# A change to a kernel

A Trainium2 kernel in raw Bass. Each change is traced through the code before it is run; then its result is given, and at the end why.

## The inputs

From the reference program:

~~~python
D_MODEL = 1024
BATCH = 1
SEQ = 256
DEPTH = 2
F32 = jnp.float32
PLE_DIM = 256
EPS = 1e-6
NEG = -1e30
TINY = 1e-30
SSD_W = D_MODEL
SSD_HEAD_DIM = 64
SSD_H = SSD_W // SSD_HEAD_DIM
SSD_G = 2
SSD_HG = SSD_H // SSD_G
SSD_N = 128
SSD_CONV = 5
SSD_XBC = SSD_W + 2 * SSD_G * SSD_N
SSD_CHUNK = 64
HG_W = D_MODEL
HG_HEAD_DIM = 128
HG_H = HG_W // HG_HEAD_DIM
HG_CHUNK = 16
ML_W = D_MODEL
ML_HEAD_DIM = 128
ML_H = ML_W // ML_HEAD_DIM
ML_CHUNK = 64
N_BRANCH = 3
D_FF = 2816
FFN_CONV = 3
IN_SIZES = (SSD_W, SSD_XBC, 2 * SSD_H,
            HG_W, 2 * HG_W, HG_W, HG_W,
            ML_W, ML_W, ML_W, 2 * ML_H, 2 * ML_H, ML_W,
            N_BRANCH * D_MODEL)
N_IN = sum(IN_SIZES)
DEPTH_2 = 1
MIX_WIDTH = D_MODEL
ATTN_WIDTH = MIX_WIDTH // 2
POOL_WIDTH = MIX_WIDTH - ATTN_WIDTH
N_DIFF_HEADS = 4
DIFF_HEAD_DIM = ATTN_WIDTH // (2 * N_DIFF_HEADS)
DIFF_VALUE_DIM = 2 * DIFF_HEAD_DIM
ROT_DIM = DIFF_HEAD_DIM // 4
ROPE_THETA = 500000.0
Q_BLOCK = 128
TOP_K_IN_GROUP = 2
def setup_inputs(seed=0):
    out = dict(first_inputs(seed))
    for name, value in second_inputs(seed + 1).items():
        if name != "x":
            out[name + "_2"] = value
    return out
def setup_inputs(seed=0):
    import zlib
    import numpy as np
    out = dict(_drawn_inputs(seed))
    spreads = {}
    factors = {'ssd_d': 6.849,
     'ssd_norm_g': 3.826,
     'hg_lb_raw': 5.278,
     'hg_norm_g': 6.539,
     'ml_i_bias': 8.0,
     'ml_norm_g': 7.413,
     'norm_ffn_g': 2.998,
     'ffn_conv_b': 3.005,
     'norm1_g_2': 8.0,
     'lambda_q1_2': 8.0,
     'lambda_k1_2': 8.0,
     'lambda_q2_2': 3.501,
     'lambda_k2_2': 8.0,
     'subln_g_2': 8.0,
     'pool_scale_2': 4.29,
     'norm2_g_2': 6.824,
     'b_router_group_2': 8.0,
     'b_router_expert_2': 8.0,
     'final_g_2': 2.957}
    for name, (base, spread) in spreads.items():
        noise = np.random.default_rng([zlib.crc32(name.encode()), seed]).standard_normal(out[name].shape)
        drawn = base * np.exp(spread * noise) if base else spread * noise
        out[name] = jnp.asarray(drawn.astype(out[name].dtype))
    for name, factor in factors.items():
        out[name] = (out[name] * factor).astype(out[name].dtype)
    return out
~~~

## The kernel

This version passes the check below. Parts that the changes do not touch are left out, as marked.

~~~python
from contextlib import ExitStack
import numpy as np
import concourse.bass as bass
from concourse import mybir
F32 = mybir.dt.float32
U32 = mybir.dt.uint32
F32R = mybir.dt.float32r
I32 = mybir.dt.int32
ONE_BITS = 0x3F800000
ALU = mybir.AluOpType
ACT = mybir.ActivationFunctionType
AX_X = mybir.AxisListType.X
P = 128
D = 1024
S = 256
KC = D // P
# ... lines 17 to 23 left out
SSD_CONV, FFN_CONV = 5, 3
FF = 2816
HG_DELAY = 1
FC = FF // P
UC = 2 * P
UNIT = KC * UC
RING = 4
ERING = 12
E_EARLY = 5
GBANKS = 3
# ... lines 34 to 58 left out
POS = {n: at for at, n in enumerate(ORDER)}
def bank_uses():
    use, out = 0, {}
# ... lines 62 to 93 left out
CON = {}
# ... lines 95 to 99 left out
NCON = _at
# ... lines 101 to 179 left out
    def __init__(self, sem, per_layer, credit=0):
        self.sem, self.per, self.credit = sem, per_layer, credit
    def at(self, lay, n):
        return lay * self.per + (self.credit + n)
class Steps:
    def __init__(self, eng, sem):
        self.eng, self.sem, self.n = eng, sem, 0
    def done(self, ins):
        ins.then_inc(self.sem, 1)
        self.n += 1
    def wait(self, back=0):
        self.eng.wait_ge(self.sem, self.n - back)
def program(nc, stream, par_d, con_d, x_d, par2_d, con2_d, out, upto=None):
    ctx = ExitStack()
    with ctx:
# ... lines 195 to 198 left out
        with nc.sbuf_tensor("ring", [P, RING, UNIT], F32) as ring, nc.sbuf_tensor("arena", [P, 130, S], F32) as arena:
            pass
        ring_r = sb("ring_r", [P, RING, UNIT], F32R)
        as_r, at = {}, 0
# ... lines 203 to 208 left out
        with nc.sbuf_tensor("u", [P, KC, S], F32) as u:
# ... lines 210 to 212 left out
        con = sb("con", [P, NCON])
        rows = sb("rows", [96, S])
# ... lines 215 to 238 left out
        Z, XBC, XTOK, CB = 0, 8, 20, 28
# ... lines 240 to 242 left out
        HF, HQ, HV, HG, HK, HVT = 42, 58, 66, 74, 82, 98
        HE = (8, 16)
        HATT, HSMALL = 24, 41
        MQ, MK, MO, MERGED = 106, 114, 66, 122
        MVT, ME, MA, HSUM, GH, GM = 32, (51, 54), (82, 85), 98, 88, 8
        HID, FT, PLE, PLG = 8, (98, 100), 42, 50
        WHI, UHI, HIDHI = (58, 66, 74), 82, 102
# ... lines 250 to 261 left out
        banks = [ctx.enter_context(nc.psum_tensor(f"bank{i}", [P, 512], F32)) for i in range(8)]
        G, A = banks[:GBANKS], banks[GBANKS:]
        E4 = G + [A[4]]
        ident = con[:, CON["ident"]:CON["ident"] + P]
        ones = con[:, CON["ones"]:CON["ones"] + P]
# ... lines 267 to 302 left out
        landed = [sem(f"weights_landed{i}") for i in range(RING)]
# ... lines 304 to 307 left out
        dve_step, act_step, eps_set = sem("dve_step"), sem("act_step"), sem("eps_set")
        unit_done = signal("unit_done", UNITS)
# ... lines 310 to 390 left out
        ple_cp = signal("ple_copied", 1)
# ... lines 392 to 406 left out
        gate_ok, hide_ok, y2_fin = sem("expert_gate"), sem("expert_hidden"), sem("x_final")
# ... lines 408 to 504 left out
        sched += [("products", gh), ("products", gh + 1), ("mlA", 0), ("mlA", 1), ("split", gh + 2), ("read", gh),
                  ("xsplit", (1, range(4))), ("hi", gh + 3), ("read", gh + 1)]
# ... lines 507 to 532 left out
        sched += [("hi", bh + 3), ("xhi", (3, range(2))), ("mlcentre", 1), ("mlprime", 0), ("products", bh + 2), ("read", bh + 1),
# ... lines 534 to 538 left out
        sched += [("unit", out_), ("split", out_ + 3), ("unit", out_ + 1), ("square", 0), ("split", up), ("unit", out_ + 2),
                  ("square", 1), ("unit", out_ + 3), ("square", 2), ("square", 3), ("norm", 1), ("parts", 1), ("split", up + 1), ("unit", OF["ple"])]
# ... lines 541 to 549 left out
        for at, n in enumerate(tail):
# ... lines 551 to 581 left out
        @block.sync
        def _(sp):
            total = n_units if upto and not second else B2 + MOE
            sp.dma_start(con[:, 0:2 * P], con_d[:, 0:2 * P]).then_inc(con_in, 16)
# ... lines 586 to 592 stand in the diff
                for r in range(RING):
                    sp.wait_ge(unit_done.sem, i * RING + (r - RING + 1))
                    sp.dma_start(ring[:, r, :], stream[i * RING + r]).then_inc(landed[r], 16)
            for n in range(looped * RING, total):
                sp.wait_ge(unit_done.sem, n - RING + 1)
                sp.dma_start(ring[:, n % RING, :], stream[n]).then_inc(landed[n % RING], 16)
                early = n - B2 - 5
                if second and 0 <= early < E_EARLY:
                    sp.wait_ge(h_new.sem, h_new.at(DEPTH, 0))
                    sp.dma_start(e_slot(early), stream[B2 + MOE + early]).then_inc(e_landed[early], 16)
            if second:
                for n in range(E_EARLY, ERING):
                    free = n - E_EARLY + WOUT2 + 1 if n < 8 else ROUTER - 1 if n < 11 else ROUTER
                    sp.wait_ge(unit_done.sem, B2 + free + 1)
                    sp.dma_start(e_slot(n), stream[B2 + MOE + n]).then_inc(e_landed[n], 16)
                with sp.Fori(1, EXPERTS * 6 // ERING) as i:
                    for r in range(ERING):
                        sp.wait_ge(unit_done.sem, i * ERING + (B2 + MOE + r - ERING + 1))
                        sp.dma_start(e_slot(r), stream[i * ERING + (B2 + MOE + r)]).then_inc(e_landed[r], 16)
            if not upto or upto == "dense":
                for n in range(2):
                    sp.wait_ge(y2_fin, 5 + n)
                    sp.dma_start(out[:, n * 4 * S:(n + 1) * 4 * S], flat(4 * n, 4)).then_inc(stored, 16)
                sp.wait_ge(stored, 32)
        @block.gpsimd
        def _(pool):
# ... lines 619 to 646 left out
        def _(pe):
            RHS = {"bs": Z}
# ... lines 649 to 652 left out
            def unit(lay, n):
# ... lines 654 to 657 left out
                else:
                    pe.wait_ge(landed[POS[n] % RING], 16 * (lay * (UNITS // RING) + POS[n] // RING + 1))
# ... lines 660 to 662 left out
                slot = ring[:, POS[n] % RING, :]
                if kind == "down" and n < OF["down"] + 3:
                    pe.wait_ge(hlo_ok.sem, hlo_ok.at(lay, (8, 16, 22)[sub]))
                if kind == "ple":
                    pe.wait_ge(ym_fin.sem, ym_fin.at(lay, 4))
                    w = slot.rearrange("p (k m) -> p k m", k=2)
# ... lines 669 to 676 left out
                bank = G[use % GBANKS]
                if sub == 0 and kind not in ("hi", "mv") and (lay or use >= GBANKS):
                    f = freed[use % GBANKS]
                    pe.wait_ge(f.sem, f.at(lay, use // GBANKS))
# ... lines 681 to 686 stand in the diff
                elif kind == "hi":
                    late = (n - OF["hi"]) % 2
                    whi, wlo = (x.rearrange("p (k m) -> p k m", k=4) for x in (high(n), ring_r[:, POS[n] % RING, :]))
                    uhi, ulo = chunks_r(UHI, KC), chunks_r(ULO1, KC)
                    for i in range(T):
# ... lines 692 to 694 left out
                        for part, (xx, wx) in enumerate(((uhi, whi), (ulo, whi), (uhi, wlo))):
                            if part == 2 and i == 0:
                                pe.wait_ge(wlo_ok.sem, wlo_ok.at(lay, NTH_SPLIT[n] + 1))
                            for k in range(4):
                                mm = pe.matmul(G[use % GBANKS][:, :], xx[:, 4 * late + k, i * P:(i + 1) * P], wx[:, k, :],
                                               start=(not late and part == k == 0), stop=(late == 1 and part == 2 and k == 3),
                                               skip_group_check=True)
                elif kind == "mv":
                    late = (n - OF["mv"]) % 2
                    wt = slot.rearrange("p (k m) -> p k m", k=4)
                    for i in range(T):
# ... lines 706 to 708 left out
                        for k in range(4):
                            mm = pe.matmul(G[use % GBANKS][:, :], u[:, 4 * late + k, i * P:(i + 1) * P], wt[:, k, :],
                                           start=(not late and k == 0), stop=(late == 1 and k == 3), skip_group_check=True)
                elif n in NTH_SPLIT:
# ... lines 713 to 731 left out
                    if first is not None:
                        late = LATE.get(n, KC)
                        for k0, k1 in ((0, late), (late, KC)):
                            for part, ww in enumerate((whi, wlo)):
                                if part == 1 and k0 < k1:
                                    pe.wait_ge(wlo_ok.sem, wlo_ok.at(lay, NTH_SPLIT[n] + 1))
                                for c in range(2):
                                    for k in range(k0, k1):
                                        if part == c == 0 and k % 2 == 0:
                                            pe.wait_ge(uhi_ok.sem, uhi_ok.at(lay, 4 * first + k // 2 + 1))
                                        pe.matmul(bank[:, c * S:(c + 1) * S], ww[:, k, c * P:(c + 1) * P], yhi[k] if xhi is None else xhi[:, k, :],
                                                  start=(c == part == k == 0), stop=False, skip_group_check=True)
                        pe.wait_ge(ulo_ok.sem, ulo_ok.at(lay, first + 1))
                        for c in range(2):
                            for k in range(KC):
                                mm = pe.matmul(bank[:, c * S:(c + 1) * S], whi[:, k, c * P:(c + 1) * P], xlo[:, k, :],
                                               start=False, stop=(k == KC - 1), skip_group_check=True)
                        mm.then_inc(unit_done.sem, 1)
                        return
                    for c in range(2):
                        for part, xx in enumerate((xhi, xlo)):
                            for k in range(ks):
                                pe.matmul(bank[:, c * S:(c + 1) * S], whi[:, k, c * P:(c + 1) * P], yhi[k] if xx is None else xx[:, k, :],
                                          start=(sub == 0 and c == part == k == 0), stop=False, skip_group_check=True)
                    pe.wait_ge(wlo_ok.sem, wlo_ok.at(lay, NTH_SPLIT[n] + 1))
                    for c in range(2):
                        for k in range(ks):
                            mm = pe.matmul(bank[:, c * S:(c + 1) * S], wlo[:, k, c * P:(c + 1) * P], yhi[k] if xhi is None else xhi[:, k, :],
                                           start=False, stop=(end and k == ks - 1), skip_group_check=True)
# ... lines 761 to 766 left out
            def ada_products(w, m, b):
                for k in range(2):
                    for g in range(4):
                        mm = pe.matmul(G[b][32 * g:32 * g + 32, m * UC:(m + 1) * UC],
                                       mod[:, 64 + 2 * g + k:65 + 2 * g + k].broadcast_to([P, 32]), w[:, 2 * g + k, :],
                                       start=(k == 0), stop=(k == 1))
                mm.then_inc(unit_done.sem, 1)
            def ada_columns(n, b, at):
                pe.wait_ge(ada_cp, n + 1)
                for c in range(4):
                    for g in QUARTERS:
# ... lines 778 to 783 stand in the diff
                    mm = pe.matmul(A[4][:, 0:S], ones, arena[:, SQ + c, :], start=(c == 0), stop=(c == KC - 1))
                if j == 3:
                    mm.then_inc(ss_ready.sem, 1)
            def turn(src, done, lay, wait):
                for q in range(4):
# ... lines 789 to 792 left out
            def item(kind, k, lay):
                if kind in ("unit", "products"):
                    unit(lay, k)
                elif kind == "ada":
# ... lines 797 to 800 left out
                        pe.wait_ge(freed[use % GBANKS].sem, freed[use % GBANKS].at(lay, use // GBANKS))
                    for m in range(2):
                        at = POS[ADA1 + 2 * k + m]
                        pe.wait_ge(landed[at % RING], 16 * (lay * (UNITS // RING) + at // RING + 1))
                        ada_products(ring[:, at % RING, :].rearrange("p (k m) -> p k m", k=KC), m, use % GBANKS)
# ... lines 806 to 815 stand in the diff
                        pe.transpose(A[3][:, i * P:i * P + 96], rows[0:96, i * P:(i + 1) * P], ident[0:96, 0:96])
                        mm = pe.transpose(A[3][:, i * P + 96:(i + 1) * P], dtr[0:32, i * P:(i + 1) * P], ident[0:32, 0:32])
                    mm.then_inc(rowsT.sem, 1)
                elif kind == "rows2":
                    pe.wait_ge(con_rest, 16)
                    pe.wait_ge(tok_ok.sem, tok_ok.at(lay, 1))
                    tri = ("fw", "bw")
                    for i in range(T):
                        for d, src, dst in ((0, 0, 0), (1, 16, 16), (0, 64, 32), (1, 72, 40)):
                            n = 16 if src < 64 else 8
                            for j in range(T):
                                for g in QUARTERS:
                                    at = j * S + i * P + g
                                    mm = pe.matmul(A[2][g:g + 32, i * 48 + dst:i * 48 + dst + n], cn(tri[d], at, at + 32),
                                                   tok[:, j, src:src + n], start=(j == 0), stop=(j == T - 1),
                                                   skip_group_check=True)
# ... lines 832 to 876 left out
                elif kind == "ssd_norm":
                    pe.wait_ge(ysq.sem, ysq.at(lay, 1))
                    for g in range(2):
                        for c in range(4):
                            mm = pe.matmul(A[0][:, g * S:(g + 1) * S], ones, arena[:, XBC + 4 * g + c, :],
                                           start=(c == 0), stop=(c == 3))
                    mm.then_inc(yss.sem, 1)
                elif kind == "hgB":
# ... lines 885 to 888 left out
                    elif k == 0:
# ... lines 890 to 892 left out
                        pe.wait_ge(*evac(lay, last("hi")))
                        pe.wait_ge(*evac(lay, last("hi") - 1))
# ... lines 895 to 934 left out
                elif kind == "hnorm":
                    pe.wait_ge(hsq.sem, hsq.at(lay, 1))
                    for c in range(KC):
                        mm = pe.matmul(A[c // 2][:, c % 2 * S:c % 2 * S + S], ones, arena[:, HE[0] + c, :],
                                       start=True, stop=True)
                    mm.then_inc(hss.sem, 1)
                elif kind == "mlB":
                    if k:
                        pe.wait_ge(matt.sem, matt.at(lay, k))
                    else:
                        pe.wait_ge(hrs.sem, hrs.at(lay, 4))
                        pe.wait_ge(ones_ok.sem, ones_ok.at(lay, 1))
                        for n in (last("mv") - 1, last("mv")):
# ... lines 948 to 952 left out
                elif kind == "mlC":
# ... lines 954 to 957 left out
                    for t, d, parts in ((0, 0, ((0, 0),)), (0, 1, ((256, 0), (512, 1))),
                                        (1, 0, ((128, 0), (384, 1))), (1, 1, ((640, 1),))):
                        for n, (at, i) in enumerate(parts):
                            mm = pe.matmul(A[3 + t][:, d * 129:(d + 1) * 129], w[:, at:at + P], mvtok[:, i, k, :],
                                           start=(n == 0), stop=(n == len(parts) - 1))
                    mm.then_inc(mnum.sem, 1)
                elif kind == "mlturn":
                    pe.wait_ge(mhn.sem, mhn.at(lay, k + 1))
                    for q in (2 * k, 2 * k + 1):
                        for a in range(2):
                            for i in range(T):
                                mm = pe.transpose(A[q][:, a * S + i * P:a * S + (i + 1) * P], hsum[:, i, 2 * q + a, :], ident)
# ... lines 970 to 975 stand in the diff
                pe.wait_ge(*landed2(m))
                pe.wait_ge(freed[b].sem, before)
                w = ring[:, m % RING, :].rearrange("p (k m) -> p k m", k=KC)
                for c in range(2):
                    for k in range(KC):
                        if m == WIN_AT[0] and c == 0:
                            pe.wait_ge(u_ready.sem, u_ready.at(DEPTH, KC + k + 1))
                        mm = pe.matmul(G[b][:, c * S:(c + 1) * S], w[:, k, c * P:(c + 1) * P], x[:, k, :],
# ... lines 984 to 991 left out
            def ada_pair(n):
                b, before = PAIR_BANK[n]
                pe.wait_ge(freed[b].sem, before)
                for m in range(2):
                    at = PAIR_AT[n] + m
                    pe.wait_ge(*landed2(at))
                    ada_products(ring[:, at % RING, :].rearrange("p (k m) -> p k m", k=KC), m, b)
# ... lines 999 to 1039 left out
            def values(hd):
# ... lines 1041 to 1043 left out
                for j in range(T):
                    mm = pe.matmul(G[2][:, hd % 2 * S:hd % 2 * S + S], v2tok[:, j, hd * P:(hd + 1) * P],
# ... lines 1046 to 1057 left out
            def out_products(n, ks, first, last):
                m = WOUT2 + n
                if first:
                    pe.wait_ge(*landed2(m))
                    if n < 2:
                        pe.wait_ge(freed[n].sem, UB2 + 5)
                    else:
                        pe.wait_ge(sc_exp, 12)
                w = ring[:, m % RING, :].rearrange("p (k m) -> p k m", k=KC)
                for c in range(2):
                    for k in ks:
                        mm = pe.matmul(OUT_BANK[n][:, c * S:(c + 1) * S], w[:, k, c * P:(c + 1) * P], arena[:, O2 + k, :],
                                       start=(first and c == 0 and k == ks[0]), stop=(last and k == ks[-1]), skip_group_check=True)
                if last:
                    mm.then_inc(unit_done.sem, 1)
            pool, heads = range(4, KC), range(4)
            pe.wait_ge(lam_in, 1)
            pe.matmul(A[3][:, 0:2], con[0:64, CON["ones"]:CON["ones"] + P], small[0:64, 0:2], start=True, stop=True)\
                .then_inc(lam_mm, 1)
            ada_pair(0)
            norm2(2)
# ... lines 1079 to 1084 stand in the diff
            ada_pair(1)
            win(4)
            rope_turn(2)
            ada_cols2(1)
# ... lines 1089 to 1115 left out
            out_products(0, pool, True, False)
            turn_weights(2)
            out_products(1, pool, True, False)
            values(2)
# ... lines 1120 to 1137 stand in the diff
            w = ring[:, ROUTER % RING, :].rearrange("p (k m) -> p k m", k=KC)
            for i in range(T):
                o = A[0][:, i * 64:i * 64 + 36]
                for k in range(KC):
                    if i == 0:
                        pe.wait_ge(u_ready.sem, u_ready.at(DEPTH, 2 * KC + k + 1))
                    for g in QUARTERS:
                        pe.matmul(o[g:g + 32], u[:, k, i * P + g:i * P + g + 32], w[:, k, 0:36], start=(k == 0), stop=False,
                                  skip_group_check=True)
                mm = pe.matmul(o, con[0:1, CON["ones"]:CON["ones"] + P], p2("b_route", 0, 36)[0:1], start=False, stop=True,
                               skip_group_check=True)
            mm.then_inc(unit_done.sem, 1)
            for q in range(4):
# ... lines 1151 to 1156 stand in the diff
                for j in range(T):
                    for g in QUARTERS:
                        pe.matmul(A[0][g:g + 32, 256 + 32 * i:288 + 32 * i], cn("fw", j * S + i * P + g, j * S + i * P + g + 32),
                                  member[:, j], start=(j == 0), stop=(j == T - 1), skip_group_check=True)
            for j in range(T):
                for g in QUARTERS:
# ... lines 1163 to 1168 stand in the diff
                pe.matmul(A[4][:, 0:S], ones[0:32, :], arena[0:32, ROW, :], start=True, stop=True).then_inc(wb_mm, 1)
            def dense():
                pe.wait_ge(utT_cp, 4)
                moe_units((0, 0), 0, None, False)
# ... lines 1173 to 1184 left out
            def pick_tokens(q):
# ... lines 1186 to 1188 left out
                for c in range(KC):
                    for i in range(T):
                        for g in QUARTERS:
                            mm = pe.matmul(G[1][g:g + 32, c * 2 * SLOTS:(c + 1) * 2 * SLOTS],
                                           utok[:, i, c * P + g:c * P + g + 32], pick2[:, i, :],
                                           start=(i == 0), stop=(i == T - 1), skip_group_check=True)
                mm.then_inc(x_mm, 1)
            def slot_gate_up(i, c):
# ... lines 1197 to 1202 left out
                for j in range(4):
# ... lines 1204 to 1206 left out
                    for k in range(2):
                        for g in QUARTERS:
                            mm = pe.matmul(G[0][g:g + 32, 0:S], xe[:, 2 * j + k, a * SLOTS:(a + 1) * SLOTS],
                                           w[:, k, g * 8:g * 8 + S], start=(j == k == 0), stop=(j == 3 and k == 1),
                                           skip_group_check=True)
# ... lines 1212 to 1227 left out
            def slot_down(i, c):
# ... lines 1229 to 1232 left out
                for j in range(2):
# ... lines 1234 to 1236 left out
                    for k in range(2):
                        for g in QUARTERS:
                            mm = pe.matmul(G[2][g:g + 32, 0:S], hte[:, k, j, :],
                                           w[:, k, g * 8:g * 8 + S], start=(j == k == 0), stop=(j == 1 and k == 1),
                                           skip_group_check=True)
                    mm.then_inc(unit_done.sem, 1)
            def slot_sum(i, c):
# ... lines 1244 to 1247 left out
                for n in range(2):
                    for g in QUARTERS:
                        row = slice(g, g + 32)
                        mm = pe.matmul(A[g // 32][:, n * S:n * S + S], flat(YE, 1)[row, n * P:(n + 1) * P],
                                       arena[row, WNOW[c % 2], :], start=(start and n == 0), stop=False, skip_group_check=True)
# ... lines 1253 to 1283 left out
            def moe_units(first, e_gate, e_down, start):
# ... lines 1285 to 1291 left out
                for j in range(4) if e_gate is not None else ():
# ... lines 1293 to 1295 left out
                    for b in range(4):
                        for c in range(2):
                            for k in range(2):
                                mm = pe.matmul(E4[b][:, c * S:(c + 1) * S], w[:, k, c * 512 + b * P:c * 512 + (b + 1) * P],
                                               u[:, 2 * j + k, :], start=(j == c == k == 0), stop=(j == 3 and k == 1),
                                               skip_group_check=True)
# ... lines 1302 to 1307 left out
                for j in range(2):
# ... lines 1309 to 1311 left out
                    for ch in range(KC):
                        for k in range(2):
                            mm = pe.matmul(A[ch // 2][:, ch % 2 * S:ch % 2 * S + S], w[:, k, ch * P:(ch + 1) * P],
                                           arena[:, HIDE[par_e] + 2 * j + k, :],
                                           start=(start and ch % 2 == 0 and j == k == 0),
                                           stop=False, skip_group_check=True)
                    mm.then_inc(unit_done.sem, 1)
                    n += 1
            pe.wait_ge(path_ok, 1)
            some_over = pe.value_load(path[0:1, 0:1].bitcast(I32), min_val=0, max_val=ONE_BITS)
            with pe.If(some_over == 0):
# ... lines 1323 to 1328 stand in the diff
            st = Steps(act, act_step)
            def unit(lay, n):
                kind, j = KINDS[n], n - OF[KINDS[n]]
                j = j // 2 if kind in ("gs", "bs") else j
                if kind in ("bs", "bh", "bm", "out", "down") or kind in ("hi", "mv") and j % 2 == 0:
                    return
                act.wait_ge(unit_done.sem, unit_done.at(lay, POS[n] + 1))
                if kind == "hi":
                    for i in range(T):
                        use = USE[n - 1 + i]
                        act.activation(hvtok[:, i, j // 2 * 512:j // 2 * 512 + 512], G[use % GBANKS][:, :], ACT.Copy)\
                            .then_inc(freed[use % GBANKS].sem, 1)
                    return
                if kind == "mv":
                    for i in range(T):
                        use = USE[n - 1 + i]
                        act.activation(mvtok[:, i, j // 2 * 4:j // 2 * 4 + 4, 0:P],
                                       G[use % GBANKS][:, :].rearrange("p (a s) -> p a s", a=4), ACT.Copy)\
                            .then_inc(freed[use % GBANKS].sem, 1)
                    return
                if kind == "ple":
                    for q in range(4):
                        a = act.activation(flat(PLE + 2 * q, 2), A[q][:, :], ACT.Copy)
                    a.then_inc(ple_cp.sem, 1)
                    return
                bank, f = G[USE[n] % GBANKS], freed[USE[n] % GBANKS]
                if kind == "rows":
                    act.activation(rows[:, :], bank[0:96, 0:S], ACT.Identity, bias=pc("row_b")[0:96]).then_inc(f.sem, 1)
                elif kind in ("xbc", "up"):
# ... lines 1358 to 1360 left out
                    for c in range(2):
                        if conv:
                            ch, width, wn, bn, dst = 2 * j + c, SSD_CONV, "conv_w", "conv_b", XBC + 2 * j + c
                        else:
                            ch, width, wn, bn, dst = j + FC * c, FFN_CONV, "fconv_w", "fconv_b", FT[j % 2] + c
                        a = act.activation(arena[:, dst, :], bank[:, c * S:(c + 1) * S], ACT.Identity,
                                           scale=pc(wn, ch * width + width // 2), bias=pc(bn, ch))
                    a.then_inc(center.sem, 1)
                else:
                    dst = {"z": Z, "hf": HF, "hq": HQ, "hg": HG, "mq": MQ, "mk": MK, "mo": MO,
# ... lines 1371 to 1377 left out
            def prime():
                act.preload_act_table_set("natural_log_exp_and_others")
# ... lines 1380 to 1383 left out
            def ada_read(n, b, done, at):
                act.wait_ge(*done)
                act.activation(flat(at, 2), G[b][:, :], ACT.Copy).then_inc(ada_cp, 1)
# ... lines 1387 to 1391 left out
            def item(kind, k, lay):
# ... lines 1393 to 1396 left out
                elif kind == "norm":
                    if k == lay == 0:
                        prime()
# ... lines 1400 to 1405 left out
                elif kind == "next_square":
                    if k == 3:
                        prime()
# ... lines 1409 to 1476 left out
                elif kind == "ssd_norm":
                    act.wait_ge(yz_ok.sem, yz_ok.at(lay, 1))
                    act.activation(flat(XBC, KC), flat(Z, KC), ACT.Square).then_inc(ysq.sem, 1)
# ... lines 1480 to 1505 left out
                elif kind == "hnorm":
                    act.wait_ge(ho_cp.sem, ho_cp.at(lay, 4))
                    act.activation(flat(HE[0], KC), flat(HQ, KC), ACT.Square).then_inc(hsq.sem, 1)
                    prime()
# ... lines 1510 to 1526 left out
                elif kind == "mlprime":
                    prime()
# ... lines 1529 to 1535 left out
                elif kind in ("split", "hi"):
                    i = NTH_SPLIT[k]
                    act.wait_ge(landed[POS[k] % RING], 16 * (lay * (UNITS // RING) + POS[k] // RING + 1))
# ... lines 1539 to 1548 left out
                    act.activation(high(k), ring[:, POS[k] % RING, :], ACT.Copy).then_inc(whi_ok.sem, 1)
                elif kind == "hsplit":
                    act.wait_ge(hid_ok.sem, hid_ok.at(lay, k + 1))
                    act.activation(flat_r(HIDHI + k, 1), arena[:, HID + k, :], ACT.Copy)\
                        .then_inc(hhi_ok.sem, 1)
                elif kind == "hid":
                    act.wait_ge(*evac(lay, OF["up"] + k))
# ... lines 1556 to 1561 stand in the diff
                    elif n == 3:
# ... lines 1563 to 1569 stand in the diff
                rstd_of(A[4][:, 0:S], rstd[:, 0, 0, :], rstd[:, 1, 0, :], D, rs_ready)
            def modulate2(n):
                for c in range(KC if n == 2 else 6):
                    act.wait_ge(ur_ready.sem, ur_ready.at(n - 2, c // 2 + 1))
                    scale, shift = ((48, 0), (56, 24))[n - 2]
# ... lines 1575 to 1578 left out
            act.wait_ge(eps_set, 1)
# ... lines 1580 to 1588 left out
            def win_read(j):
# ... lines 1590 to 1592 left out
                act.activation(flat(Q2 + 2 * j, 2), G[b][:, :], ACT.Copy).then_inc(freed[b].sem, 1)
# ... lines 1594 to 1603 left out
            def sums_read(n):
                act.wait_ge(o2_ok, 2 * n + 2)
                act.activation(flat(O2 + 2 * n, 2), G[2][:, :], ACT.Copy).then_inc(freed[2].sem, 1)
# ... lines 1607 to 1635 left out
            prime()
# ... lines 1637 to 1664 left out
            def slots_in(q):
                act.wait_ge(x_mm, q + 1)
                act.activation(flat(XE, 2), G[1][:, :], ACT.Copy).then_inc(x_cp, 1)
            def gate(r, c):
# ... lines 1669 to 1671 left out
                act.activation(arena[0:64, SGE, :], G[0][0:64, 0:S], ACT.Silu).then_inc(sg_ok, 1)
            def outputs(r, c):
# ... lines 1674 to 1676 left out
                act.activation(arena[:, YE, :], G[2][:, 0:S], ACT.Copy).then_inc(ye_cp, 1)
# ... lines 1678 to 1702 left out
        def _(dve):
# ... lines 1704 to 1706 left out
            def taps(lay, n, width, wn, chans, dsts):
                bank, f = G[USE[n] % GBANKS], freed[USE[n] % GBANKS]
                offs = [j for j in range(width) if j != width // 2]
                for a, j in enumerate(offs):
                    d = j - width // 2
                    lo, hi = max(0, -d), S - max(0, d)
# ... lines 1713 to 1777 left out
            def item(kind, k, lay):
# ... lines 1779 to 1795 left out
                elif kind == "ada_cols":
                    n, b = lay * PAIRS1 + k, USE[ADA1 + 2 * k] % GBANKS
                    dve.wait_ge(ada_mm, n + 1)
                    V.tensor_copy(mod[:, 4 * n:4 * n + 4], G[b][:, 0:4]).then_inc(freed[b].sem, 1)
                elif kind in ("xsplit", "xlo"):
                    k, pieces = k
                    at, hi = ((None, UHI2), (HQ, YHHI), (MO, YMHI), (MERGED, MGHI), (None, UHI))[k - 1]
# ... lines 1803 to 1837 left out
                elif kind == "rows":
                    dve.wait_ge(*evac(lay, OF["rows"]))
                    stt(rtmp[:, 0, :], rows[:, :], -1.0, rows[:, :], ALU.mult, ALU.max).then_inc(sp_abs.sem, 1)
# ... lines 1841 to 2095 left out
                elif kind in ("split", "lo"):
                    dve.wait_ge(whi_ok.sem, whi_ok.at(lay, NTH_SPLIT[k] + 1))
                    w = ring[:, POS[k] % RING, :]
# ... lines 2099 to 2107 left out
                elif kind == "ple_add":
                    dve.wait_ge(*evac(lay, OF["pleg"] + k))
                    dve.wait_ge(ple_cp.sem, ple_cp.at(lay, 1))
# ... lines 2111 to 2114 left out
            def norm2(n, scale, shift):
                dve.wait_ge(rs_ready.sem, rs_ready.at(DEPTH, n))
                if shift is None:
                    for c in range(KC):
# ... lines 2119 to 2121 left out
                            ins.then_inc(u_ready.sem, 1)
                        if n != 1 and c in (3, KC - 1):
                            ins.then_inc(y2_fin, 1)
                    return
# ... lines 2126 to 2131 stand in the diff
                    item(kind, k, lay)
            if not second:
                return
            dve.wait_ge(par2_in, 48)
# ... lines 2136 to 2144 left out
            def ada_keep2(n):
                b, at = PAIR_BANK[n][0], DEPTH * PAIRS1 * 4 + 4 * n
                dve.wait_ge(ada_mm, DEPTH * PAIRS1 + n + 1)
                tt(mod[:, at:at + 4], G[b][:, 0:4], p2("b_ada", at, 4), ALU.add).then_inc(freed[b].sem, 1)
# ... lines 2149 to 2158 left out
            W = S + 16
            pa = flat(PADA, 5)[:, 0:4 * W].rearrange("p (g w) -> p g w", g=4)
            pb = flat(PADB, 5)[:, 0:4 * W].rearrange("p (g w) -> p g w", g=4)
            def pool_means():
# ... lines 2163 to 2169 left out
                for g in range(4):
# ... lines 2171 to 2178 left out
                    hi = W - lo if g else W
                    st.done(tt(dst[:, g + 1:4, lo + k:hi - k], src[:, g + 1:4, lo:hi - 2 * k], src[:, g + 1:4, lo + 2 * k:hi], ALU.add))
# ... lines 2181 to 2328 left out
            hot8, slot = view(270, 8), view(300, 32)
# ... lines 2330 to 2386 left out
            def slot_hidden(r, c):
# ... lines 2388 to 2390 left out
                tt(arena[0:64, HSE, :], arena[0:64, SGE, :], G[0][64:128, 0:S], ALU.mult).then_inc(hs_ok, 1)
# ... lines 2392 to 2397 left out
            slots2 = slot.rearrange("p i (q e) -> p i q e", e=2)
# ... lines 2399 to 2438 left out
            for c in range(KC):
                ins = stt(h[:, c, :], A[c // 2][:, c % 2 * S:c % 2 * S + S], mod[:, 40 + c:41 + c], h[:, c, :], ALU.mult, ALU.add)
                if c % 2:
                    ins.then_inc(y2_fin, 1)
            norm2(4, "fin2_g", None)
def units(w):
    n = w.shape[1]
    return w.reshape(KC, P, n // UC, UC).transpose(2, 1, 0, 3).reshape(n // UC, P, UNIT)
def units_by_token(w):
    return w.reshape(2, 4, P, 2, 512).transpose(3, 0, 2, 1, 4).reshape(4, P, UNIT)
def by_channel(v):
    return v.reshape(-1, P).T
def layer_units(i, lay, ada):
    sizes = (("z", D), ("xbc", 1536), ("dt", 32), ("hq", D), ("hf", 2 * D), ("hi", D), ("hg", D), ("mq", D), ("mk", D),
             ("mv", D), ("mi", 16), ("mf", 16), ("mo", D), ("gates", 3 * D))
    seg, at = {}, 0
    for name, n in sizes:
        seg[name] = i["w_in"][lay][:, at:at + n]
        at += n
# ... lines 2458 to 2464 stand in the diff
    parts.append(units(i["w_up"][lay].reshape(D, 2, FC, P).transpose(0, 2, 1, 3).reshape(D, FC * UC)))
    down = np.zeros((3 * D, D), np.float32)
    down[:FF] = i["w_down"][lay]
    parts.append(down.reshape(3, KC, P, 4, UC).transpose(3, 0, 2, 1, 4).reshape(12, P, UNIT))
    parts.append(i["w_ple"][lay].reshape(2, P, D).transpose(1, 0, 2).reshape(1, P, UNIT))
    parts.append(units(i["w_ple_gate"][lay]))
    parts.append(ada[2 * PAIRS1 * lay:2 * PAIRS1 * (lay + 1)])
    return np.concatenate(parts)[ORDER]
def layer_parameters(i, lay):
    par = np.zeros((P, NPAR), np.float32)
# ... lines 2475 to 2477 left out
    put("conv_w", i["ssd_conv_w"][lay].reshape(SSD_CONV, 12, P).transpose(2, 1, 0).reshape(P, 60))
# ... lines 2479 to 2484 left out
    put("fconv_w", i["ffn_conv_w"][lay].reshape(FFN_CONV, 2 * FC, P).transpose(2, 1, 0).reshape(P, 132))
    put("fconv_b", by_channel(i["ffn_conv_b"][lay]))
    row_b = np.zeros((P, 1), np.float32)
# ... lines 2488 to 2491 left out
    put("a_log", i["ssd_a_log"][lay].reshape(32, 1))
    put("lb_raw", np.concatenate([by_channel(i["hg_lb_raw"][j].ravel()) for j in range(DEPTH)], 1))
    put("lb_mask", np.tile(np.array([[1.0, float(lay >= 1)]], np.float32), (P, 1)))
    put("p", i["p"][lay, 0].T.reshape(2, P, S).transpose(1, 0, 2).reshape(P, 2 * S))
    return par
def second_units(i):
    router = np.zeros((D, UC), np.float32)
# ... lines 2499 to 2501 left out
    gate_up = gate_up.reshape(EXPERTS, 4, 2, P, D).transpose(0, 1, 3, 2, 4).reshape(EXPERTS, 4, P, UNIT)
    down = i["w_down_2"][0].reshape(EXPERTS, 2, 2, P, D).transpose(0, 1, 3, 2, 4).reshape(EXPERTS, 2, P, UNIT)
    experts = np.concatenate([gate_up, down], 1)
    order = moe_order()
    first = np.zeros((WOUT2, P, UNIT), np.float32)
    first[list(WIN_AT)] = units(i["w_in_2"][0])[list(WIN_ORDER)]
    first[[at + m for at in PAIR_AT for m in range(2)]] = units(i["w_ada_2"][0])[DEPTH * 2 * PAIRS1:]
    return np.concatenate([first, units(i["w_out_2"][0]), units(router),
                           experts[[e for e, _ in order], [j for _, j in order]]])
def second_parameters(i):
    par = np.zeros((P, NPAR2), np.float32)
# ... lines 2513 to 2521 left out
    put("w_pool", i["w_pool_2"][0].transpose(1, 0, 2).reshape(P, 4 * P))
    put("b_route", np.concatenate([i["b_router_group_2"][0], i["b_router_expert_2"][0]])[None])
    return par
def kernel(**inputs):
# ... lines 2526 to 2528 left out
    x = i["x"][0].T.reshape(KC, P, S).transpose(1, 0, 2).reshape(P, KC * S)
    arrays = {
        "stream": np.concatenate([layer_units(i, lay, units(i["w_ada_2"][0])) for lay in range(DEPTH)] + [second_units(i)]),
# ... lines 2532 to 2542 left out
    return r.results[0]["out"].reshape(P, KC, S).transpose(2, 1, 0).reshape(1, S, D)
~~~

## The check

Each version is built for the chip and then run in the instruction-level simulator with its race detector on. The run must end, and the outputs must be finite and agree with the reference within bounds. A version can fail by a data race, a semaphore race, a deadlock, NaN or inf, wrong values, a read of memory that it has not written, or a refusal by the build. The simulator fills memory that was never written with NaN and refuses most reads of bytes that still belong to an earlier tile. The race detector takes semaphore waits and drains, with what follows from them, as order. Queue order serves between TensorE's matmuls and transposes, except in the row-tile case below; on another engine it does not order a compute instruction's write after an earlier compute instruction's read, whatever the distance. It also counts as data races, when nothing orders them, two engines on one PSUM bank and 32-partition quadrant, reads included; two matmuls from different row tiles of one tiling mode into one bank and quadrant; and two Pool instructions in which different Q7 cores both read or both write the same 16 partitions, the cores being counted from each operand's start partition. A wait on an engine's compute instruction covers its earlier compute instructions. Most reads of SBUF or PSUM bytes last written under another tensor's name are refused, padding included.

## Change 1, to the kernel above

~~~diff
--- before.py
+++ after.py
@@ -586,7 +586,8 @@
             for n in range(RING):
                 if n == 0:
                     sp.wait_ge(x_in[1], 16)
-                sp.dma_start(ring[:, n, :], stream[n]).then_inc(landed[n], 16)
+                part = KC * 96 if n == 0 else UNIT
+                sp.dma_start(ring[:, n, 0:part], stream[n][:, 0:part]).then_inc(landed[n], 16)
             sp.dma_start(con[:, 2 * P:NCON], con_d[:, 2 * P:NCON]).then_inc(con_rest, 16)
             looped = min(total, B2) // RING
             with sp.Fori(1, looped) as i:
@@ -681,6 +682,7 @@
                 w = slot.rearrange("p (k m) -> p k m", k=KC)
                 x = u if kind not in RHS else chunks(RHS[kind], KC)
                 if kind == "rows":
+                    w = slot[:, 0:KC * 96].rearrange("p (k m) -> p k m", k=KC)
                     for k in range(KC):
                         pe.wait_ge(u_ready.sem, u_ready.at(lay, k + 1))
                         mm = pe.matmul(bank[0:96, 0:S], w[:, k, 0:96], u[:, k, :], start=(k == 0), stop=(k == KC - 1))
@@ -778,6 +780,9 @@
                         mm = pe.matmul(G[b][g:g + 32, c:c + 1], flat(at, 2)[:, c * P + g:c * P + g + 32], cn("quarters", 0, 1),
                                        start=True, stop=True)
                 mm.then_inc(ada_mm, 1)
+            def keep_clock(place, n, width=S):
+                for _ in range(n):
+                    pe.matmul(place, ones, con[:, 0:width], start=True, stop=True, skip_group_check=True)
             def norm_sum(lay, before, j):
                 pe.wait_ge(sq_ready.sem, sq_ready.at(lay, before + j + 1))
                 for c in (2 * j, 2 * j + 1):
@@ -806,10 +811,21 @@
                 elif kind == "ada_cols":
                     ada_columns(lay * PAIRS1 + k, USE[ADA1 + 2 * k] % GBANKS, ADA_L[k])
                 elif kind == "norm":
+                    if not lay and not k:
+                        pe.wait_ge(eps_set, 1)
+                        for _ in range(9):
+                            pe.matmul(A[3][:, 0:S], arena[:, Z, 0:P], arena[:, Z, :], start=True, stop=True, skip_group_check=True)
                     for j in range(4 if k or not lay else 0):
                         norm_sum(lay, 4 * k, j)
+                    if not lay and not k:
+                        keep_clock(A[3][:, 0:S], 6)
                 elif kind == "next_sum":
+                    if k == 3:
+                        pe.wait_ge(ple_cp.sem, ple_cp.at(lay, 1))
+                        keep_clock(A[3][:, 0:S], 9)
                     norm_sum(lay + 1, 0, k)
+                    if k == 3:
+                        keep_clock(A[3][:, 0:S], 6)
                 elif kind == "rows1":
                     pe.wait_ge(rows_ok.sem, rows_ok.at(lay, 1))
                     for i in range(T):
@@ -970,6 +986,8 @@
                         mm.then_inc(mhT.sem, 1)
             def norm2(n, pieces=range(4)):
                 for j in pieces:
+                    if n == 4:
+                        keep_clock(A[4][:, S:2 * S], 2)
                     norm_sum(DEPTH, 4 * (n - 1), j)
             def gemm2(m, x):
                 b, before = use2(m)
@@ -1079,6 +1097,7 @@
             ada_cols2(0)
             if upto == "ada":
                 return
+            keep_clock(A[2][:, 0:S], 8)
             win(0)
             win(2)
             rope_turn(0)
@@ -1120,18 +1139,19 @@
             turn_weights(3)
             out_products(2, pool, True, False)
             values(3)
-            out_products(3, pool, True, False)
             pe.wait_ge(o2_sq, 1)
             pe.wait_ge(sc_exp, 16)
             for hd in range(HEADS2):
                 mm = pe.matmul(A[2 + hd // 2][:, hd % 2 * S:hd % 2 * S + S], ones, arena[:, SQ + hd, :], start=True, stop=True)
             mm.then_inc(o2_ss, 1)
+            out_products(3, pool, True, False)
             pe.wait_ge(o2_fin, 1)
             for n in range(4):
                 out_products(n, heads, False, True)
                 if n > 1:
                     norm2(3, [n - 2])
             norm2(3, (2, 3))
+            keep_clock(A[2][:, 0:S], 10)
             if upto == "attn":
                 return
             pe.wait_ge(*landed2(ROUTER))
@@ -1151,6 +1171,7 @@
                 for c in range(4):
                     mm = pe.transpose(A[1 + q][:, c * P:(c + 1) * P], u[:, q % 2 * 4 + c, q // 2 * P:(q // 2 + 1) * P], ident)
                 mm.then_inc(utT, 1)
+            keep_clock(A[0][:, 384:512], 24, P)
             pe.wait_ge(r_mem, 1)
             member = flat(MEMBER, 1)[:, 0:64].rearrange("p (i n) -> p i n", i=T)
             for i in range(T):
@@ -1163,6 +1184,7 @@
                     mm = pe.matmul(A[0][g:g + 32, 320:352], ones[:, g:g + 32], member[:, j], start=(j == 0), stop=(j == T - 1),
                                    skip_group_check=True)
             mm.then_inc(r_cum, 1)
+            keep_clock(A[0][:, 384:512], 16, P)
             def spread_row(e):
                 pe.wait_ge(wb_free, e + 1)
                 pe.wait_ge(r_wT, e + 2)
@@ -1323,6 +1345,8 @@
                 compact()
             with pe.Else():
                 dense()
+            pe.wait_ge(y2_fin, 1)
+            keep_clock(A[4][:, S:2 * S], 3)
             norm2(4)
         @block.scalar
         def _(act):
@@ -1556,6 +1580,8 @@
                     act.activation(arena[:, FT[k % 2], :], arena[:, FT[k % 2], :], ACT.Silu).then_inc(silu_ok.sem, 1)
             def norm2(n):
                 x = h[:].rearrange("p c s -> p (c s)")
+                if n == 4:
+                    prime()
                 for j in range(4 if n > 1 else 0):
                     if n == 2:
                         act.wait_ge(u_ready.sem, u_ready.at(DEPTH, 2 * j + 2))
@@ -1563,7 +1589,7 @@
                         act.wait_ge(h_new.sem, h_new.at(DEPTH, j + 1))
                     elif n == 4:
                         act.wait_ge(y2_fin, j + 1)
-                    if n > 2 and j == 2:
+                    if n == 3 and j == 2:
                         prime()
                     act.activation(flat(SQ + 2 * j, 2), x[:, j * 512:(j + 1) * 512], ACT.Square).then_inc(sq_ready.sem, 1)
                 act.wait_ge(ss_ready.sem, ss_ready.at(DEPTH, n))
@@ -2126,6 +2152,8 @@
                 for j in range(4):
                     tt(u[:, 2 * j:2 * j + 2, :], h[:, 2 * j:2 * j + 2, :], rstd[:, 1, 0:1, :].broadcast_to([P, 2, S]), ALU.mult)\
                         .then_inc(ur_ready.sem, 1)
+            st.done(V.memset(arena[:, Z, :], 0.0))
+            st.wait()
             V.memset(eps[:], EPS).then_inc(eps_set, 1)
             for lay in range(n_layers):
                 for kind, k in sched:
@@ -2458,7 +2486,9 @@
     rows = np.zeros((D, UC), np.float32)
     rows[:, 0:32], rows[:, 32:48], rows[:, 64:80] = seg["dt"], seg["mi"], seg["mf"]
     g = seg["gates"]
-    parts = [units(rows)] + [(units_by_token if k in ("hi", "mv") else units)(seg[k])
+    packed = np.zeros((1, P, UNIT), np.float32)
+    packed[0, :, :KC * 96] = rows[:, :96].reshape(KC, P, 96).transpose(1, 0, 2).reshape(P, KC * 96)
+    parts = [packed] + [(units_by_token if k in ("hi", "mv") else units)(seg[k])
                              for k in ("z", "xbc", "hf", "hq", "hi", "hg", "mq", "mk", "mv", "mo")]
     parts.append(np.stack([units(g[:, :D]), units(i["w_br_ssd"][lay])], 1).reshape(8, P, UNIT))
     parts += [units(w) for w in (g[:, D:2 * D], g[:, 2 * D:], i["w_br_hg"][lay], i["w_br_ml"][lay], i["w_out"][lay])]
~~~

### Trace

1. The hunks, in diff order.
- SP: the first DMA of ring slot 0 shrinks to columns 0:768 (`KC * 96`) of 2048. `landed[0]` still gets 16.
- PE `rows`: the view of the slot becomes `[P, 8, 96]` over columns 0:768.
- New `keep_clock`: `ones` x `con[:, 0:width]` into a given PSUM place, `start=True, stop=True`, no semaphore.
- `norm` at layer 0: 9 matmuls on `arena[:, Z]` into A[3] after `eps_set`, then 6 more.
- `next_sum` 3: a wait on `ple_cp`, 9 matmuls into A[3], and 6 after the sum.
- `norm2(4)` on PE: 2 matmuls into `A[4][:, S:2*S]` before every piece.
- 8 matmuls into A[2] before `win(0)`.
- `out_products(3, pool, ...)` moves behind the `o2_ss` matmuls. 10 matmuls into A[2] follow `norm2(3)`.
- 24 matmuls into `A[0][:, 384:512]` before the `r_mem` wait, and 16 after `r_cum`.
- A `y2_fin` wait and 3 matmuls into A[4] before `norm2(4)`.
- ACT: `prime()` for n == 4 moves to the front.
- DVE: memset of `arena[:, Z, :]` before the eps memset.
- Host: the rows unit is packed at 96 columns per k.

2. Rows packing. The host writes `rows[:, :96].reshape(KC, P, 96).transpose(1, 0, 2)` into columns 0:768, so column k*96+m holds row k*128+p, column m. PE reads `slot[:, 0:KC * 96]` as `(k m)`, k=8, m=96, which is the same index. Used columns end at 80 (`rows[:, 64:80]`), below 96. Does anyone read columns 768:2047 of slot 0 before unit 4 fills it? If the rows unit stands first in the stream, its only reader takes 0:768. `ORDER` is left out, but the special first DMA fits only that position. Layer 1's unit is loaded whole through the loop and has the same packing. No fault appears here.

3. First warm-up. DVE does `V.memset(arena[:, Z, :], 0.0)`, `st.wait()`, then the eps memset with `.then_inc(eps_set, 1)`. PE waits `eps_set` >= 1, so the zeros are written, and under the name `arena`. Adding one to `dve_step` keeps `Steps.n` in line, since both move together. A later ACT write of Z (the z unit) waits for `unit_done`, which comes from later PE work. A[3] = bank 6 is next written by PE's `rows1` transposes. Nothing printed reads it earlier. The 6 matmuls after `norm_sum` read `con[:, 0:256]`, exactly the first DMA's range, and `norm_sum` already reads `ones`. Closed.

4. `next_sum` 3. `ple_cp.at(lay, 1)` is lay+1, incremented once per layer by ACT's last copy out of A[3]. Can the wait hang? `norm_sum(lay+1, 0, 3)` needs the fourth square, which needs h after `ple_add`, and `ple_add` waits on `ple_cp`. The new wait asks for something the next instruction needed anyway. A[3]'s ACT read is covered by that wait. The sums sit in A[4], a different bank, so `start=True` in A[3] clears none of their bits. Closed.

5. A[2] before `win(0)` and the reorder. `out_products(3, pool, True, False)` raises no semaphore when `last` is False, so moving it changes no `unit_done` count. Its waits, `landed2` and `sc_exp` 12, are weaker than the `sc_exp` 16 already passed. `OUT_BANK` is left out. The 10 matmuls into A[2] follow `norm2(3)`, whose squares wait on `h_new`, thus after the reads of the output banks; the `o2_ss` sums are covered by the `o2_fin` wait. No fault shows in these lines.

6. Router. The logits go to `o = A[0][:, i * 64:i * 64 + 36]`, i = 0, 1, so bank 3 columns 0:36 and 64:100 on all 128 partitions. `mm.then_inc(unit_done.sem, 1)` releases the reader. Next come `for q in range(4):`, four transposes into `A[1 + q]`, and `mm.then_inc(utT, 1)`; no wait stands in that loop. Then `keep_clock(A[0][:, 384:512], 24, P)` writes bank 3, and only afterwards comes `pe.wait_ge(r_mem, 1)`.

Is the read of the logits ordered before these 24 writes? The reader's line is left out, but PSUM can be read only by ScalarE or VectorE, and the membership behind `r_mem` is made from those logits. The logits must therefore be read out of bank 3 after the router's `unit_done` increment and before `r_mem`. Between that increment and the 24 matmuls PE waits on nothing. Columns 384:512 are disjoint from the logits, but the Trainium skill's PSUM page states that a TensorE write with another engine's read on one bank and quadrant collides even on disjoint columns. The output has 128 partitions, so every quadrant is hit. Before the change PE's next write to bank 3 stood behind `r_mem`. This is a race on every schedule, because no edge exists.

7. The second A[0] burst. After `mm.then_inc(r_cum, 1)`, 16 matmuls write bank 3 columns 384:512. The cumulative counts at columns 256:352 are being released to a reader by that same increment, and no wait separates them. The same unordered pair arises again.

8. `norm2(4)`. Before the first piece, `pe.wait_ge(y2_fin, 1)` orders PE after DVE's first two final updates. These read A[0], while the earlier readers of A[4] precede the last expert sums. Values: `keep_clock(A[4][:, S:2 * S], 2)` runs before each piece j, with `start=True`. A[4] is one bank, 512 columns, and the sum lives in columns 0:256. Does the flag touch the sum's bits? The Trainium skill's PSUM page says that the first-matmul flag clears the bits of the whole 2 KiB bank in the quadrants written, leaving data. For j=0 it is harmless, as c=0 has `start=True`. For j=1 the bits are cleared again, so c=2 with `start=False` overwrites and c=3 adds. The same happens at j=2 and j=3. The final sum holds only chunks 6 and 7 of 8, about a quarter, so the final rstd is roughly doubled. That is finite and wrong.

9. Moved `prime()` on ACT for n == 4 only preloads earlier. For n == 3 it stays at j == 2. Closed.

10. Weighing. Two faults are certain: unordered PE writes to bank 3 beside the reading of the router logits and counts, and the cleared accumulation in bank 7 at the final norm. The router comes well before the final norm, and the race detector reports the missing order irrespective of timing. The forecast is a PSUM bank race at the router's `keep_clock`, with wrong values as the fault behind it.

Verdict before the run: it fails with a data race (chance of passing: 3 in 100).

### Result

The version failed with a data race.

~~~text
PsumBankConflict: PSUM bank conflict (core 0): DVE READ(bank3) and the earlier PE WRITE(bank3) both use PSUM bank 3, partitions 0-31, and nothing orders them: the earlier instruction is PE instruction #11052 and engine DVE is only synchronized with PE instructions through #11034.
Prior Instruction I-12524 :  PE Matmult out=[dt.float32@bank3_set+384:[[512, 128], [1, 128]]] in=[dt.float32@con_set:[[2209, 128], [1, 128]], dt.float32@con_set+128:[[2209, 128], [1, 128]]] start_tensor_calc=True stop_tensor_calc=True tile_size=(128, 128) tile_position=(0, 0) 
Current Instruction I-19208 : DVE TensorCopy wait:S[unit_done]>=265 out=[dt.float32@arena_set+13824:[[33280, 128], [1, 72]]] in=[dt.float32@bank3_set:[[512, 128], [64, 2], [1, 36]]]  update:S[dve_step]++1
~~~

## Trying a fix

Step 6 found this: PE #11052 writes bank3 columns 384:512 while the DVE TensorCopy, waiting on `unit_done` >= 265, reads the logits; DVE is synchronized only through #11034. Steps 7 and 8 name two siblings, so a repair needs a drained bank, `G[0]`, for all three bursts.

~~~diff
--- before.py
+++ after.py
@@ -988,5 +988,5 @@
                 for j in pieces:
                     if n == 4:
-                        keep_clock(A[4][:, S:2 * S], 2)
+                        keep_clock(G[0][:, S:2 * S], 2)
                     norm_sum(DEPTH, 4 * (n - 1), j)
             def gemm2(m, x):
@@ -1172,5 +1172,5 @@
                     mm = pe.transpose(A[1 + q][:, c * P:(c + 1) * P], u[:, q % 2 * 4 + c, q // 2 * P:(q // 2 + 1) * P], ident)
                 mm.then_inc(utT, 1)
-            keep_clock(A[0][:, 384:512], 24, P)
+            keep_clock(G[0][:, 384:512], 24, P)
             pe.wait_ge(r_mem, 1)
             member = flat(MEMBER, 1)[:, 0:64].rearrange("p (i n) -> p i n", i=T)
@@ -1185,5 +1185,5 @@
                                    skip_group_check=True)
             mm.then_inc(r_cum, 1)
-            keep_clock(A[0][:, 384:512], 16, P)
+            keep_clock(G[0][:, 384:512], 16, P)
             def spread_row(e):
                 pe.wait_ge(wb_free, e + 1)
~~~

`G[0]` likely holds the first output product; its reader precedes `h_new`, whose squares `norm2(3)` awaits. PE writes it next for experts, with `start=True`. At the final norm its gate and up readers precede the hidden values that PE has consumed. The sum in `A[4]` then keeps its bits, so all eight chunks add up. The remaining risk is a left-out reader of bank 0 or a further fault after the router, which the stopped run could not show. Chance of passing: 86 in 100.

The patched version passed the check.

Of the two faults that the try calls siblings, only step 7's is the same kind of race; step 8's is a cleared sum, which needed a bank other than the sum's. The run reports nothing unordered on bank 0 in the branch that it took, and the outputs agree; the patched version was not run on a chip. The patch cures the fault: no wait is added, and all three bursts keep their counts and widths. No run tested the second and third edits alone. Which reader drains `G[0]` before each burst rests on left-out lines, also where the forecast omits "likely", at "its gate and up readers precede the hidden values".

## Why change 1 failed

The Trainium skill's PSUM page gives the deciding rule: two engines collide by bank and quadrant, so disjoint columns do not help. Before the change, `pe.wait_ge(r_mem, 1)` stood ahead of PE's next write to the logits' bank.

On a chip the read would go wrong if the two overlapped: that page measures `PSUM_COLLISION` with status 1004 and wrong data read. Overlap itself was not run.

The trace in hindsight. The forecast was right, decided by step 6, which named the logit read, bank 3 and the missing wait. False: step 5, "Its waits, `landed2` and `sc_exp` 12, are weaker than the `sc_exp` 16 already passed". That holds for `sc_exp` only; `landed2` is a separate DMA wait that `sc_exp` does not imply. Step 5 also never tested the 8 matmuls before `win(0)`, and its `OUT_BANK` and step 8's earlier `A[4]` readers rest on left-out lines.

Step 8's second fault follows from the PSUM page, but the failing run stopped before it; the patched version does not have it, since the burst between the pieces uses `G[0]`. The 3 matmuls into `A[4]` before `norm2(4)` stay and do no harm, as the sum has not begun. Step 7's race was not reported separately. Step 2's doubt is settled: the packing stays in the patched version, which passed.

To carry over. When filler matmuls are added to keep TensorE busy, check by bank and 32-partition quadrant, not by columns, whether another engine's read or write there is left unordered with the filler. Check too whether their `start=True` falls inside an open accumulation in the same bank and quadrant.
